# A change to a kernel

A Trainium2 kernel in Tile for eight cores. Each change is traced through the code before it is run; then its result is given, and at the end why.

## The inputs

From the reference program:

~~~python
D_MODEL = 2048
BATCH = 1
SEQ = 256
DEPTH = 1
RMS_EPS = 1e-6
ATTN_HEADS = 16
ATTN_HEAD_DIM = 128
Q_LORA = 512
KV_LORA = 256
IDX_HEADS = 16
IDX_DIM = 64
INDEX_TOPK = 256
Q_BLOCK = 128
SSM_EXPAND = 2
SSM_INNER = SSM_EXPAND * D_MODEL
SSM_HEAD_DIM = 64
SSM_HEADS = SSM_INNER // SSM_HEAD_DIM
SSM_GROUPS = 8
SSM_HEADS_PER_GROUP = SSM_HEADS // SSM_GROUPS
SSM_STATE = 128
SSM_CONV = 4
SSM_CONV_DIM = SSM_INNER + 2 * SSM_GROUPS * SSM_STATE
SSM_CHUNK = 256
PEER_HEADS = 8
PEER_NKEYS = 128
PEER_EXPERTS = PEER_NKEYS * PEER_NKEYS
PEER_KEY_DIM = 128
PEER_TOPK = 16
PEER_BLOCK = 128
IN_WIDTHS = (Q_LORA, KV_LORA, IDX_DIM, IDX_HEADS, SSM_INNER, SSM_CONV_DIM, SSM_HEADS, D_MODEL, D_MODEL)
IN_WIDTH = sum(IN_WIDTHS)
IN_OFFSETS = tuple(int(o) for o in np.cumsum(IN_WIDTHS)[:-1])
kernel_name = "hybrid_dsa_mamba2_peer_block"
~~~

## The kernel

This version passes the check below. Parts that the changes do not touch are left out, as marked.

~~~python
import ml_dtypes
import numpy as np
from concourse import bass, mybir
BF = mybir.dt.bfloat16
F32 = mybir.dt.float32
U32 = mybir.dt.uint32
ALU = mybir.AluOpType
ACT = mybir.ActivationFunctionType
AX = mybir.AxisListType
G8 = [list(range(8))]
EIGHT = ("core_a", "core_b", "hbm")
EPS = 1e-6
NEG = -1.0e30
SENT = -3.0e38
KB = 1024
# ... lines 16 to 24 left out
def _tables():
    selx = np.zeros((8, 128, 2, 4, 32), np.float32)
    nonc = np.zeros((8, 32, 256), np.float32)
    a16 = np.zeros((8, 128, 16), np.float32)
    for c in range(8):
        for tt in range(2):
# ... lines 31 to 33 left out
        a16[c] = 16 * c + np.arange(16)[None, :]
# ... lines 35 to 38 left out
    ident = np.eye(128, dtype=np.float32)
# ... lines 40 to 42 left out
    const = np.concatenate([ident, np.ones((128, 128), np.float32), fold, hm, iota], axis=1)
# ... lines 44 to 49 left out
    constb = np.concatenate([ident, 0.5 * ident, tri, tri, fold8, selrow.reshape(128, 1024)], axis=1)
    return per_core, np.ascontiguousarray(const), constb.astype(ml_dtypes.bfloat16)
def kernel(tc, ins, outs):
    nc = tc.nc
    V, S, P, T, SY = nc.vector, nc.scalar, nc.gpsimd, nc.tensor, nc.sync
    pid = nc.partition_id()
    per_core_np, const_np, constb_np = _tables()
    per_core_d = nc.inline_tensor(per_core_np, name="percore")
    const_d = nc.inline_tensor(const_np, name="constt")
    constb_d = nc.inline_tensor(constb_np, name="consttb")
    with tc.manual_schedule(engines={mybir.EngineType.PE, mybir.EngineType.DVE, mybir.EngineType.Activation, mybir.EngineType.Pool}), tc.sbuf_pool(name="small", bufs=1) as sm, tc.sbuf_pool(name="arena", bufs=1) as ar, \
            tc.psum_pool(name="pa", bufs=3) as ppa, tc.psum_pool(name="pf", bufs=5) as ppf:
        def at(shape, dtype, off, name, bufs=1):
            return ar.tile(shape, dtype, name=name, offset=off, bufs=bufs)
        def pa(shape, dtype=F32):
            return ppa.tile(shape, dtype, name="pa", tag="pa")
        def pf(shape, dtype=F32):
            return ppf.tile(shape, dtype, name="pf", tag="pf")
        def allgather(pairs, pattern="R p f -> S p R f", stream=None):
            with tc.collective(replica_groups=G8, shared_outs=[d for d, _ in pairs], sems=1, stream=stream) as cc:
                n = 0
                for d, s in pairs:
                    n += cc.remote_dma_broadcast_einops(d, s, remote_sem=cc.sems[0], repeat=pattern)
                cc.wait_inc(cc.sems[0], n, acquire=[d for d, _ in pairs])
                return cc.last_trigger
# ... lines 75 to 86 left out
        def ld(out, in_, depth=3, behind=None):
            i = SY.dma_start(out=out, in_=in_).ins
            if behind is not None:
                tc.add_manual_dep(i, behind.ins.name, SYNC, reason="behind a send")
            if chain:
                tc.add_manual_dep(i, chain[-1].name, ORDER, reason="load order")
            if len(chain) >= depth:
                tc.add_manual_dep(i, chain[-depth].name, SYNC, reason="load depth")
            chain.append(i)
            return i
        RA = Region(0, 64 * KB)
        RM = Region(152 * KB, 184 * KB)
        constb = sm.tile([128, constb_np.shape[1]], BF, name="constb")
        S.dma_start(out=constb[:, 0:256], in_=constb_d[:, 0:256])
        identb, identh = constb[:, 0:128], constb[:, 128:256]
# ... lines 102 to 105 left out
        x_d = ins["x"]
        w_in = ins["w_in"]
        for tt in range(2):
            ld(xt[tt][:], x_d[0, tt * 128:(tt + 1) * 128, :])
        vecs = sm.tile([46, 128], BF, name="vecs")
        S.dma_start(out=vecs[0:16, :], in_=ins["g_norm1"][0, :].rearrange("(k p) -> k p", p=128))
# ... lines 112 to 116 left out
        warm = sm.tile([128, 1], BF, name="warm")
        S.activation(warm[:], onesb[:], ACT.Square)
        mhalf = sm.tile([128, 8], F32, name="mhalf")
        V.memset(mhalf[:], -0.5)
# ... lines 121 to 127 stand in the diff
        hm = const[:, 288:292]
        iota = const[:, 292:420]
        cw, cb = ins["conv_w"], ins["conv_b"]
        P.dma_start(out=vecs[36:40, :], in_=cw[0, :, bass.ds(pid * 128 + 4096, 128)])
        P.dma_start(out=vecs[40:41, :], in_=cb[0:1, bass.ds(pid * 128 + 4096, 128)])
        P.dma_start(out=vecs[41:45, :], in_=cw[0, :, bass.ds(pid * 128 + 5120, 128)])
        P.dma_start(out=vecs[45:46, :], in_=cb[0:1, bass.ds(pid * 128 + 5120, 128)])
        for j in range(4):
            S.dma_start(out=vecs[16 + 4 * j:20 + 4 * j, :],
                        in_=cw[0, j, bass.ds(pid * 512, 512)].rearrange("(c p) -> c p", p=128))
# ... lines 138 to 143 stand in the diff
        SY.dma_start(out=hv[:, 0:1], in_=ins["dt_bias"][0, :].rearrange("(h o) -> h o", o=1))
# ... lines 145 to 153 stand in the diff
        V.memset(dch[:], 0.0)
        cins = [RM([128, 259], BF, f"cin{i}") for i in range(6)]
        for i in range(6):
            V.memset(cins[i][:, 0:3], 0.0)
        ths = [RM([128, 256], F32, f"th{i}") for i in range(2)]
        bct = RM([128, 2, 256], BF, "bct")
        xsT = RM([128, 4, 256], BF, "xsT")
        WG0 = RA.cur
        RA.cur += 18 * KB
        WG = Region(WG0, WG0 + 18 * KB)
# ... lines 164 to 166 left out
        cm = [RA([128, 106], F32, f"cm{tt}") for tt in range(2)]
        call = [RA([128, 848], F32, f"call{tt}") for tt in range(2)]
        wiq = RA([128, 4, 1024], BF, "wiq")
        rowv = RA([128, 512 + 256 + 128 + 128 + 512 + 8], BF, "rowv")
        wuq = RA([128, 4, 256], BF, "wuq")
# ... lines 172 to 183 stand in the diff
        xb = [pf([128, 4, 256], BF) for _ in range(4)]
        for tt in range(2):
# ... lines 186 to 191 stand in the diff
        def gmul(k):
            V.tensor_tensor(wgf[:, k], wc[:, k], g1T[:, k].unsqueeze(2).to_broadcast([128, 8, 106]), ALU.mult)
            S.copy(wgh[:, k], wgf[:, k])
        def hts(lo, hi):
            for k in range(lo, hi):
                V.tensor_scalar(hT[:, k, :], xT[:, k, :], g1T[:, k:k + 1], None, ALU.mult)
# ... lines 198 to 203 left out
        lat = [pa([128, 106]) for _ in range(2)]
# ... lines 205 to 218 left out
        def cdiags(*ii):
            for i in ii:
                for j in range(4):
                    S.activation(cdiag[:, i, j, :], identb, ACT.Identity, scale=vH[:, ccol(i, j):ccol(i, j) + 1])
# ... lines 223 to 225 left out
        rst = sm.tile([128, 2], F32, name="rst")
# ... lines 227 to 233 left out
        def bcast_mm(diag):
            b = pa([128, 256])
            for tt in range(2):
# ... lines 237 to 275 stand in the diff
                ld(wg[i][:, 8 * q:8 * q + 8, :],
                   w_in[0, 1024 * q:1024 * q + 1024, bass.ds(pid * 256 + 11152 + 2048 * i, 256)].rearrange("(k p) c -> p k c", p=128))
        nat = [120, 124, 88, 92, 96, 100, 12, 16, 20, 24, 104, 108, 112, 116, 144, 148]
        tra = [28] + nat[:15]
        uT, un = [None] * 16, [None] * 16
        def uload(j, behind=None):
            un[j] = at([128, 4, 512], BF, nat[j] * KB, f"un{j}")
            for g in range(4):
                ld(un[j][32 * g:32 * g + 32], ins["peer_u"][0, j * 128:(j + 1) * 128, 512 * g:512 * g + 512].rearrange("(m k) d -> k m d", k=32),
                   depth=8, behind=behind)
        def utrans(*jj):
            for j in jj:
                uT[j] = at([128, 8, 128, 2], BF, tra[j] * KB, f"uT{j}")
                src = un[j][:].rearrange("p m d -> p (m d)").bitcast(U32).rearrange("p (m h b i) -> p m b h i", m=4, h=2, b=8)
                dst = uT[j][:].rearrange("p b e z -> p (b e z)").bitcast(U32).rearrange("p (b m k) -> p m b k", b=8, m=4)
                for m in range(4):
                    V.transpose(dst[:, m], src[:, m])
# ... lines 293 to 297 left out
        def proj(i):
            b = pf([128, 256])
            for k in range(16):
                lw = wbc[i - 4][:, k, :] if i >= 4 else wxs[i // 2][:, k, (i % 2) * 128:(i % 2 + 1) * 128]
                T.matmul(b[:], lhsT=lw, rhs=hT[:, k, :], start=(k == 0), stop=(k == 15))
            return b
        def cin(i, b):
            V.tensor_tensor(cins[i][:, 3:259], b[:], rstb[:], ALU.mult)
        def conv(i):
            c = pf([128, 256])
            for j in range(4):
                T.matmul(c[:], lhsT=cdiag[:, i, j, :], rhs=cins[i][:, j:j + 256], start=(j == 0), stop=False)
            cc = ccol(i, 4)
            T.matmul(c[:], lhsT=vecs[:], rhs=identh[0:46, cc:cc + 1].to_broadcast([46, 256]), start=False, stop=True)
            S.activation(ths[i % 2 if i < 4 else 0][:], c[:], ACT.Tanh)
            return c
        def cout(i, c):
            V.scalar_tensor_tensor(bct[:, i - 4, :] if i >= 4 else xsT[:, i, :], ths[i % 2 if i < 4 else 0][:], 1.0, c[:], ALU.add, ALU.mult)
        p0 = proj(0)
        hvf = sm.tile([8, 4], F32, name="hvf")
# ... lines 318 to 326 left out
        rsc = sm.tile([128, 2, 2], F32, name="rsc")
        WG = Region(WG0, WG0 + 18 * KB)
        cqn = [WG([128, 512], F32, f"cqn{tt}") for tt in range(2)]
        cqs = [[WG([128, 512], BF, f"cqs{i}_{tt}") for tt in range(2)] for i in range(2)]
        ckn = [WG([128, 256], F32, f"ckn{tt}") for tt in range(2)]
# ... lines 332 to 335 left out
        for tt in range(2):
            S.activation(cj[:], call[tt][:, 0:512], ACT.Square, accum_out=ssc[:, 0, tt:tt + 1], scale=512.0 ** -0.5)
        for tt in range(2):
# ... lines 339 to 342 left out
        p1 = proj(1)
        kxp = pa([128, 256])
        for tt in range(2):
            T.transpose(kxp[:, tt * 128:(tt + 1) * 128], kx2[tt][:].rearrange("p a c -> p (a c)"), ident)
        wb = pa([128, 16])
        for tt in range(2):
            T.matmul(wb[:], lhsT=selx[:, tt, :], rhs=call[tt][:, 832:848], start=(tt == 0), stop=(tt == 1))
        for tt in range(2):
            S.activation(cj[:, 0:256], call[tt][:, 512:768], ACT.Square, accum_out=ssc[:, 1, tt:tt + 1], scale=256.0 ** -0.5)
        for tt in range(2):
            V.scalar_tensor_tensor(cqn[tt][:], call[tt][:, 0:512], rsc[:, 0, tt:tt + 1], rv["g_cq"], ALU.mult, ALU.mult)
# ... lines 354 to 356 left out
        for tt in range(2):
# ... lines 358 to 363 left out
                    T.matmul(sb[:, i, c, :], lhsT=cqs[i][tt][:, c * 128:(c + 1) * 128], rhs=selb[:, tt, :], start=(tt == 0), stop=(tt == 1))
        S.copy(kxT[0][:], kxp[:])
        V.tensor_tensor(kxT[1][:], kxp[:], kxT[0][:], ALU.subtract)
# ... lines 367 to 383 stand in the diff
            for i in range(2):
                for k in range(4):
                    T.matmul(qb[:, h, :], lhsT=wiq[:, k, h * 128:(h + 1) * 128], rhs=csT[i][:, k, :], start=(n == 0), stop=(n == 7))
# ... lines 387 to 398 stand in the diff
            z, g = i // 2, i % 2
            b = pa([128, 256])
            for n, (a, kk) in enumerate(((0, 0), (1, 0), (0, 1))):
                T.matmul(b[:], lhsT=qiT[a][64 * z:64 * z + 64, 4 * g:4 * g + 4, :].rearrange("p h q -> p (h q)"), rhs=kxT[kk][64 * z:64 * z + 64, :], start=(n == 0), stop=(n == 2))
# ... lines 403 to 421 stand in the diff
        def topk():
            for _ in range(8):
                V.max(m8[:], work[:])
                yield
                V.match_replace(work[:], m8[:], work[:], SENT)
                yield
        tk = topk()
        def step(n=1):
# ... lines 430 to 463 stand in the diff
            for i in range(2):
# ... lines 465 to 481 stand in the diff
        cbs = RM([128, 3, 128], BF, "cbs")
        S.copy(cbs[:], cbp[:])
        ex = sm.tile([128, 2, 8], F32, name="ex")
        V.tensor_tensor(ex[:, 0, :], c0b[:], dct[:, 0, 1, :], ALU.subtract)
# ... lines 486 to 538 stand in the diff
                for c in range(4):
                    T.transpose(b[:, i, c, :], cqs[i][tt][:, c * 128:(c + 1) * 128], identb)
            S.copy(cqT[0][:, :, tt * 128:(tt + 1) * 128], b[:, 0])
            V.tensor_copy(cqT[1][:, :, tt * 128:(tt + 1) * 128], b[:, 1])
        b = pa([128, 2, 256])
        for tt in range(2):
            for c in range(2):
# ... lines 546 to 552 stand in the diff
        vv = RA([128, 2, 2, 128], BF, "vv")
        rs8 = sm.tile([128, 2, 4], F32, name="rs8")
        def qkv(tt):
            qp = pa([128, 2, 128])
            n = 0
            for i in range(2):
# ... lines 559 to 565 stand in the diff
                    T.matmul(kp[:].rearrange("p j a d -> p (j a d)"), lhsT=ckT[i][:, k, tt * 128:(tt + 1) * 128], rhs=wukv[:, k, :], start=(n == 0), stop=(n == 3))
                    n += 1
            return qp, kp
        def qkss(tt, qp, kp):
            for j in range(2):
                S.activation(cj[:, 0:128], qp[:, j, :], ACT.Square, accum_out=ss8[:, tt, j:j + 1], scale=128.0 ** -0.5)
            for j in range(2):
                S.activation(cj[:, 0:128], kp[:, j, 0, :], ACT.Square, accum_out=ss8[:, tt, 2 + j:3 + j], scale=128.0 ** -0.5)
            S.copy(vv[:, tt], kp[:, :, 1, :])
            V.tensor_scalar(rs8[:, tt, :], ss8[:, tt, :], EPS, None, ALU.add)
            P.tensor_tensor(rs8[:, tt, :], rs8[:, tt, :], mhalf[:, 0:4], ALU.pow)
        def qknorm(tt, qp, kp):
            for j in range(2):
# ... lines 579 to 584 stand in the diff
        yj = RZ([128, 512], F32, "yj")
        msy = sm.tile([128, 2], F32, name="msy")
        rsy = sm.tile([128, 2], F32, name="rsy")
        RY = Region(cdiag0, cdiag0 + 6 * KB)
        ysT = [RY([128, 4, 128], BF, f"ysT{tt}") for tt in range(2)]
        yns = [RY([128, 512], BF, f"yn{tt}") for tt in range(2)]
        def yout(tt):
            yp = pf([128, 512])
            for h in range(8):
                T.matmul(yp[:, h * 64:(h + 1) * 64], lhsT=wd[tt][:, h, :], rhs=xdt[tt][:, h, :], start=(h == 0), stop=False)
            T.matmul(yp[:], lhsT=identb, rhs=xd[tt][:].rearrange("p h e -> p (h e)"), start=False, stop=True)
            return yp
        def ysq(tt):
            S.activation(yj[:], y2[tt][:], ACT.Square, accum_out=ssy[:, tt:tt + 1])
        def ypow(tt):
            V.tensor_scalar(msy[:, tt:tt + 1], ssy[:, tt:tt + 1], 1.0 / 512, EPS, ALU.mult, ALU.add)
            P.tensor_tensor(rsy[:, tt:tt + 1], msy[:, tt:tt + 1], mhalf[:, 0:1], ALU.pow)
        def ynorm(tt):
            V.scalar_tensor_tensor(yns[tt][:], y2[tt][:], rsy[:, tt:tt + 1], rv["g_ssm"], ALU.mult, ALU.mult)
        def ytrans(tt):
            b = pf([128, 4, 128], BF)
# ... lines 606 to 696 stand in the diff
            for j in range(2):
                for st in range(tt + 1):
                    T.transpose(tb[:, j, st, :], pb[tt][:, j, st * 128:(st + 1) * 128], identb)
            S.copy(pT[:, :, 0:tt + 1, :], tb[:, :, 0:tt + 1, :])
            return pT
        def attout2(tt, pT):
            ob = pa([128, 2, 128])
            for j in range(2):
# ... lines 705 to 717 stand in the diff
        for tt in range(2):
            xz = xown[:, tt, :].rearrange("p (c z) -> p z c", z=2)
            for z in range(2):
                T.transpose(xps[:, tt, z, :], xz[:, z, :], identb)
# ... lines 722 to 735 left out
        halves = [slice(128 * tt, 128 * tt + 128) for tt in range(2)]
        def oattn(tt):
            b = pf([128, 2, 128])
            for mc in range(2):
                for k in range(16):
# ... lines 741 to 747 stand in the diff
                for k in range(32):
# ... lines 749 to 754 stand in the diff
        sq = [RX([128, 2, 128], BF, f"sq{tt}") for tt in range(2)]
        s8 = [RS([8, 128], F32, f"s8_{tt}") for tt in range(2)]
        srow = [RS([1, 128], F32, f"srow{tt}") for tt in range(2)]
# ... lines 758 to 767 left out
        def wosum(tt):
            rb = pa([1, 128])
            for z in range(2):
                T.matmul(rb[:], lhsT=onesb[:], rhs=sq[tt][:, z, :], start=(z == 0), stop=(z == 1))
            S.copy(srow[tt][:], rb[:])
        with tc.collective(replica_groups=G8, shared_outs=[t[:] for t in mxall], sems=2, stream="x") as cc:
# ... lines 774 to 788 stand in the diff
                n = cc.remote_dma_broadcast_einops(xall[:, tt].rearrange("p b z t -> p b (z t)"), x1g[tt][:].rearrange("p z t -> p (z t)"), remote_sem=cc.sems[tt], repeat="R (b i) f -> S (R i) b f", sizes=dict(i=16))
                cc.wait_inc(cc.sems[tt], n, acquire=[xall[:, tt]])
# ... lines 791 to 800 stand in the diff
                cc.wait_inc(cc.sems[2 + tt], n, acquire=[s8[tt][:]])
        kb = pf([128, 2, 128], BF)
        for c in range(2):
            T.transpose(kb[:, c, :], keys[:, c, :], identb)
# ... lines 805 to 815 left out
        for tt in range(2):
# ... lines 817 to 822 left out
        for tt in range(2):
# ... lines 824 to 846 left out
        for tt in range(2):
# ... lines 848 to 941 left out
        def onehot_b(tt, gi):
            boh = at([128, 8, 128, 2], BF, 160 * KB + (gi % 2) * 4 * KB, f"boh{tt}_{gi}")
            V.tensor_tensor(boh[:], tvs(tt)[2][:, 8 * gi:8 * gi + 8, :].unsqueeze(2).to_broadcast([128, 8, 128, 2]),
                            iob[:].unsqueeze(1).to_broadcast([128, 8, 128, 2]), ALU.is_equal)
            return boh
# ... lines 947 to 1023 left out
        with tc.collective(replica_groups=G8, shared_outs=[t[:] for t in x1o], sems=1, stream="r") as cc:
            n = 0
            for tt in range(2):
                n += cc.remote_dma_broadcast_einops(x1o[tt][:], x1k[:, tt, :], remote_sem=cc.sems[0], rearrange="R (S p) f -> S p R f")
            cc.wait_inc(cc.sems[0], n, acquire=[t[:] for t in x1o])
# ... lines 1029 to 1035 left out
        def vchunk(i, q, mids=()):
# ... lines 1037 to 1046 left out
        def reduce(i):
            tt, d0, n = parts[i]
            for q in range(n):
                fb = pa([16, 512])
# ... lines 1051 to 1057 stand in the diff
                cc.wait_inc(cc.sems[i], n, acquire=[yrv[i][:]])
# ... lines 1059 to 1068 stand in the diff
            reduce(0)
            gat(0)
            vchunk(1, 1)
            a2a(1)
# ... lines 1073 to 1082 left out
        for i, (tt, d0, n) in enumerate(parts):
            SY.dma_start(out=out[0, tt * 128:(tt + 1) * 128, d0 * 512:(d0 + n) * 512], in_=fall[i][:])
~~~

## The check

Each version is built for the chip and then run in the instruction-level simulator with its race detector on. The run must end, and the outputs must be finite and agree with the reference within bounds. A version can fail by a data race, a semaphore race, a deadlock, NaN or inf, wrong values, a read of memory that it has not written, or a refusal by the build. The simulator fills memory that was never written with NaN and refuses most reads of bytes that still belong to an earlier tile. Tile gives a tile its slot at its first write; tiles of one tag take their slots in the order in which the code first writes them, while other ready work may be reordered; a deadlock over slots is found when the kernel is built.

## Change 1, to the kernel above

~~~diff
--- before.py
+++ after.py
@@ -121,7 +121,6 @@
         def wslice(off, per, n):
             return w_in[0, :, bass.ds(pid * per + off, n)].rearrange("(k p) c -> p k c", p=128)
         const = sm.tile([128, const_np.shape[1]], F32, name="const")
-        P.dma_start(out=const[:], in_=const_d[:])
         ident = const[:, 0:128]
         ones = const[:, 128:256]
         fold = const[:, 256:288]
@@ -138,6 +137,7 @@
         P.dma_start(out=vecs[32:36, :], in_=cb[0, bass.ds(pid * 512, 512)].rearrange("(c p) -> c p", p=128))
         g2b = sm.tile([128, 2], BF, name="g2b")
         P.dma_start(out=g2b[:], in_=ins["g_norm2"][0, :].rearrange("(p z) -> p z", z=2))
+        P.dma_start(out=const[:], in_=const_d[:])
         wdt = sm.tile([128, 16, 8], BF, name="wdt")
         ld(wdt[:], wslice(11088, 8, 8))
         hv = sm.tile([8, 2], BF, name="hv")
@@ -145,9 +145,7 @@
         SY.dma_start(out=hv[:, 1:2], in_=ins["a_log"][0, :].rearrange("(h o) -> h o", o=1))
         wxs = [at([128, 16, 256], BF, 64 * KB + i * 8 * KB, f"wxs{i}") for i in range(2)]
         ld(wxs[0][:], wslice(4944, 512, 256))
-        ld(constb[:, 256:1552], constb_d[:, 256:1552])
         wbc = [at([128, 16, 128], BF, (80 + 4 * i) * KB, f"wbc{i}") for i in range(2)]
-        ld(wbc[0][:], wslice(9040, 128, 128))
         cdiag0 = RM.cur
         cdiag = RM([128, 6, 4, 128], BF, "cdiag")
         dch = RM([128, 256], BF, "dch")
@@ -172,12 +170,21 @@
         wukv = RA([128, 2, 512], BF, "wukv")
         dcmo = RA.cur
         dcm = RA([8, 4, 256], F32, "dcm")
+        percore = sm.tile([128, per_core_np.shape[2]], F32, name="percore")
+        ld(percore[:], per_core_d[bass.ds(pid, 1), :, :].rearrange("a p f -> (a p) f"))
+        selx = percore[:, 0:256].rearrange("p (t m) -> p t m", t=2)
+        a16 = percore[:, 256:272]
+        nonc = percore[0:32, 272:528]
+        rv = {}
+        o = 0
+        for nm, n in (("g_cq", 512), ("g_ckv", 256), ("g_qn", 128), ("g_kn", 128), ("g_ssm", 512), ("d_skip", 8)):
+            ld(rowv[:, o:o + n], ins[nm][0:1, :].to_broadcast([128, n]), depth=4)
+            rv[nm] = rowv[:, o:o + n]
+            o += n
+        ld(wbc[0][:], wslice(9040, 128, 128))
         xT = at([128, 16, 256], BF, 136 * KB, "xT")
         hT = at([128, 16, 256], BF, 144 * KB, "hT")
         gps = pa([128, 16], BF)
-        T.transpose(gps[:], vecs[0:16, :], identb[0:16, 0:16])
-        g1T = sm.tile([128, 16], F32, name="g1T")
-        V.tensor_copy(g1T[:], gps[:])
         junk = at([128, 2048], BF, 88 * KB, "junk")
         junk2 = at([128, 2048], BF, 92 * KB, "junk2")
         ssq = sm.tile([128, 2], F32, name="ssq")
@@ -186,6 +193,9 @@
             for k in range(16):
                 T.transpose(xb[k // 4][:, k % 4, tt * 128:(tt + 1) * 128], xt[tt][:, k * 128:(k + 1) * 128], identb)
             if tt == 0:
+                T.transpose(gps[:], vecs[0:16, :], identb[0:16, 0:16])
+                g1T = sm.tile([128, 16], F32, name="g1T")
+                V.tensor_copy(g1T[:], gps[:])
                 S.activation(junk[:], xt[0][:], ACT.Square, accum_out=ssq[:, 0:1])
         for q in range(4):
             (S.copy if q % 2 == 0 else V.tensor_copy)(xT[:, 4 * q:4 * q + 4, :], xb[q][:])
@@ -237,39 +247,29 @@
                 T.matmul(b[:, tt * 128:(tt + 1) * 128], lhsT=ones, rhs=diag[:, tt, :], start=True, stop=True)
             return b
         dg = bcast_diag(rst)
-        hts(8, 13)
-        for tt in range(2):
-            V.tensor_scalar(cm[tt][:], lat[tt][:], rst[:, tt:tt + 1], None, ALU.mult)
-        sent = allgather([(call[tt][:].rearrange("p (r c) -> p r c", r=8), cm[tt][:]) for tt in range(2)])
+        hts(8, 10)
+        for tt in range(2):
+            gate_e1 = V.tensor_scalar(cm[tt][:], lat[tt][:], rst[:, tt:tt + 1], None, ALU.mult)
+        allgather([(call[tt][:].rearrange("p (r c) -> p r c", r=8), cm[tt][:]) for tt in range(2)])
         rbp = bcast_mm(dg)
         rstb = sm.tile([128, 256], F32, name="rstb")
-        hts(13, 16)
+        hts(10, 16)
         V.tensor_copy(rstb[:], rbp[:])
         rsth = sm.tile([128, 2], F32, name="rsth")
         V.tensor_scalar(rsth[:], rst[:], 0.5, None, ALU.mult)
-        percore = sm.tile([128, per_core_np.shape[2]], F32, name="percore")
-        ld(percore[:], per_core_d[bass.ds(pid, 1), :, :].rearrange("a p f -> (a p) f"), behind=sent)
-        selx = percore[:, 0:256].rearrange("p (t m) -> p t m", t=2)
-        a16 = percore[:, 256:272]
-        nonc = percore[0:32, 272:528]
-        rv = {}
-        o = 0
-        for nm, n in (("g_cq", 512), ("g_ckv", 256), ("g_qn", 128), ("g_kn", 128), ("g_ssm", 512), ("d_skip", 8)):
-            ld(rowv[:, o:o + n], ins[nm][0:1, :].to_broadcast([128, n]), depth=4)
-            rv[nm] = rowv[:, o:o + n]
-            o += n
         for q in range(2):
-            ld(wiq[:, 2 * q:2 * q + 2, :], ins["w_iq"][0, 256 * q:256 * q + 256, :].rearrange("(k p) c -> p k c", p=128))
+            ld(wiq[:, 2 * q:2 * q + 2, :], ins["w_iq"][0, 256 * q:256 * q + 256, :].rearrange("(k p) c -> p k c", p=128), behind=gate_e1 if q == 0 else None)
+        ld(constb[:, 256:1552], constb_d[:, 256:1552])
         ld(wbc[1][:], wslice(9040 + 1024, 128, 128))
         ld(wxs[1][:], wslice(4944 + 256, 512, 256))
+        ld(wuq[:], ins["w_uq"][0].rearrange("(k p) c -> p k c", p=128))
+        ld(wukv[:], ins["w_ukv"][0].rearrange("(k p) c -> p k c", p=128))
+        xown = RM([128, 2, 256], BF, "xown")
+        ld(xown[:], x_d[0, :, bass.ds(pid * 256, 256)].rearrange("(t p) c -> p t c", p=128))
         wz = at([128, 16, 512], BF, 88 * KB, "wz")
         for i in range(4):
             ld(wz[:, 4 * i:4 * i + 4, :],
                w_in[0, 512 * i:512 * i + 512, bass.ds(pid * 512 + 848, 512)].rearrange("(k p) c -> p k c", p=128))
-        ld(wuq[:], ins["w_uq"][0].rearrange("(k p) c -> p k c", p=128))
-        ld(wukv[:], ins["w_ukv"][0].rearrange("(k p) c -> p k c", p=128))
-        xown = RM([128, 2, 256], BF, "xown")
-        ld(xown[:], x_d[0, :, bass.ds(pid * 256, 256)].rearrange("(t p) c -> p t c", p=128))
         wg = [at([128, 16, 256], BF, (104 + 8 * i) * KB, f"wgate{i}") for i in range(2)]
         for i in range(2):
             for q in range(2):
@@ -367,17 +367,17 @@
         csT = [RA([128, 4, 32], BF, f"csT{i}") for i in range(2)]
         S.copy(csT[0][:], sb[:, 0])
         V.tensor_copy(csT[1][:], sb[:, 1])
-        cin(1, p1)
-        c0 = conv(0)
         S.activation(dcm[:, 2, :], dcm[:, 1, :], ACT.Abs, bias=hvf[:, 0:1])
         S.activation(dcm[:, 2, :], dcm[:, 2, :], ACT.Exp, scale=-1.0)
+        S.activation(dcm[:, 2, :], dcm[:, 2, :], ACT.Ln, bias=1.0)
+        cin(1, p1)
+        V.tensor_scalar(dcm[:, 3, :], dcm[:, 1, :], hvf[:, 0:1], 0.0, ALU.add, ALU.max)
         cin(4, p4)
         wm = sm.tile([128, 2, 2, 4], F32, name="wm")
         for z in range(2):
             V.tensor_tensor(wm[:, z], wb[:].rearrange("p (g a z) -> p z g a", g=2, a=4)[:, z], hm.unsqueeze(1).to_broadcast([128, 2, 4]), ALU.mult)
         w4 = sm.tile([128, 4], F32, name="w4")
         V.tensor_reduce(w4[:], wm[:].rearrange("p z g a -> p (z g) a"), AX.X, ALU.add)
-        cout(0, c0)
         qb = pa([128, 8, 32])
         for h in range(8):
             n = 0
@@ -387,12 +387,13 @@
                     n += 1
         V.tensor_scalar(rsc[:, 1], ssc[:, 1], EPS, None, ALU.add)
         P.tensor_tensor(rsc[:, 1], rsc[:, 1], mhalf[:, 0:2], ALU.pow)
-        V.tensor_scalar(dcm[:, 3, :], dcm[:, 1, :], hvf[:, 0:1], 0.0, ALU.add, ALU.max)
+        V.tensor_tensor(dcm[:, 0, :], dcm[:, 2, :], dcm[:, 3, :], ALU.add)
+        V.tensor_scalar(dcm[:, 2, :], dcm[:, 0, :], hvf[:, 2:3], -1.0, ALU.mult, ALU.mult)
+        V.memset(dcm[:, 3, :], 1.0)
         qiT = [RA([128, 8, 32], BF, f"qiT{i}") for i in range(2)]
         S.copy(qiT[0][:], qb[:])
         V.tensor_tensor(qiT[1][:], qb[:], qiT[0][:], ALU.subtract)
-        S.activation(dcm[:, 2, :], dcm[:, 2, :], ACT.Ln, bias=1.0)
-        cdiags(2, 3)
+        c0 = conv(0)
         rls = [RA([128, 256], F32, f"rl{i}") for i in range(2)]
         scp = pa([32, 256])
         def ilogits(i):
@@ -403,19 +404,32 @@
             V.tensor_scalar(rls[i % 2][:], b[:], 0.0, w4[:, i:i + 1], ALU.max, ALU.mult)
         def ifold(i):
             T.matmul(scp[:], lhsT=fold, rhs=rls[i % 2][:], start=(i == 0), stop=(i == 3))
+        V.tensor_tensor_scan(dcm[:, 1, :], dcm[:, 3, :], dcm[:, 2, :], 0.0, ALU.mult, ALU.add)
         ilogits(0)
         ilogits(1)
-        p5 = proj(5)
+        c1 = conv(1)
+        V.tensor_copy(dch[0:8, :], dcm[:, 1, :])
         ifold(0)
         ilogits(2)
+        V.tensor_tensor(dcm[:, 2, :], dcm[:, 1, :], dch[0:8, :], ALU.subtract)
         ifold(1)
         ilogits(3)
-        V.tensor_tensor(dcm[:, 0, :], dcm[:, 2, :], dcm[:, 3, :], ALU.add)
-        V.tensor_scalar(dcm[:, 2, :], dcm[:, 0, :], hvf[:, 2:3], -1.0, ALU.mult, ALU.mult)
-        cin(5, p5)
-        c4 = conv(4)
+        cout(0, c0)
+        V.tensor_copy(dch[32:40, :], dcm[:, 2, :])
+        dps = pf([128, 2, 2, 8])
+        for tt in range(2):
+            for w in range(2):
+                T.transpose(dps[:, tt, w, :], dcm[:, w, tt * 128:(tt + 1) * 128], ident[0:8, 0:8])
+        p5 = proj(5)
         ifold(2)
         ifold(3)
+        cout(1, c1)
+        V.tensor_tensor(dch[64:72, :], dcm[:, 2, :], dch[32:40, :], ALU.subtract)
+        dct = sm.tile([128, 2, 2, 8], F32, name="dct")
+        V.tensor_copy(dct[:], dps[:])
+        c4 = conv(4)
+        cin(5, p5)
+        cdiags(2, 3)
         work = RA([32, 256], F32, "work")
         V.scalar_tensor_tensor(work[:], nonc, NEG, scp[:], ALU.mult, ALU.add)
         m8 = sm.tile([32, 8], F32, name="m8")
@@ -430,34 +444,11 @@
             for _ in range(n):
                 next(tk, None)
         step()
-        V.memset(dcm[:, 3, :], 1.0)
-        step()
-        V.tensor_tensor_scan(dcm[:, 1, :], dcm[:, 3, :], dcm[:, 2, :], 0.0, ALU.mult, ALU.add)
-        step()
-        V.tensor_copy(dch[0:8, :], dcm[:, 1, :])
-        c1 = conv(1)
         cout(4, c4)
         step()
-        V.tensor_tensor(dcm[:, 2, :], dcm[:, 1, :], dch[0:8, :], ALU.subtract)
         c5 = conv(5)
-        step()
-        V.tensor_copy(dch[32:40, :], dcm[:, 2, :])
-        cout(1, c1)
-        step()
-        V.tensor_tensor(dch[64:72, :], dcm[:, 2, :], dch[32:40, :], ALU.subtract)
-        cout(5, c5)
-        p2 = proj(2)
-        dps = pf([128, 2, 2, 8])
-        for tt in range(2):
-            for w in range(2):
-                T.transpose(dps[:, tt, w, :], dcm[:, w, tt * 128:(tt + 1) * 128], ident[0:8, 0:8])
-        dct = sm.tile([128, 2, 2, 8], F32, name="dct")
-        step()
-        V.tensor_copy(dct[:], dps[:])
         c0b = sm.tile([128, 8], F32, name="c0b")
         dif = at([128, 2, 8, 128], F32, 128 * KB, "dif")
-        step()
-        cin(2, p2)
         dec = at([128, 2, 8, 128], BF, 136 * KB, "dec")
         for hp in range(4):
             b = pf([128, 2, 256])
@@ -465,17 +456,17 @@
                 T.matmul(b[:, i, :], lhsT=selrow[0:72, 2 * hp + i, :], rhs=dch[0:72, :], start=True, stop=False)
                 T.matmul(b[:, i, :], lhsT=identb, rhs=tri2, start=False, stop=True)
             if hp == 1:
-                p3 = proj(3)
+                p2 = proj(2)
             V.tensor_copy(c0b[:, 2 * hp:2 * hp + 2], b[:, :, 127])
             V.tensor_tensor(dif[:, :, 2 * hp:2 * hp + 2, :].rearrange("p t h u -> p h t u"), b[:].rearrange("p h (t u) -> p h t u", t=2),
                             dct[:, :, 1, 2 * hp:2 * hp + 2].rearrange("p t h -> p h t").unsqueeze(3).to_broadcast([128, 2, 2, 128]), ALU.subtract)
             step()
             S.activation(dec[:, :, 2 * hp:2 * hp + 2, :], dif[:, :, 2 * hp:2 * hp + 2, :], ACT.Exp)
+            if hp == 0:
+                cout(5, c5)
             if hp == 2:
-                cin(3, p3)
-                step()
-        c2 = conv(2)
-        c3 = conv(3)
+                cin(2, p2)
+        p3 = proj(3)
         cbp = pf([128, 3, 128])
         for i, (s, t) in enumerate(((0, 0), (1, 1), (0, 1))):
             T.matmul(cbp[:, i, :], lhsT=bct[:, 0, s * 128:(s + 1) * 128], rhs=bct[:, 1, t * 128:(t + 1) * 128], start=True, stop=True)
@@ -486,53 +477,12 @@
         V.tensor_tensor(ex[:, 1, :], dct[:, 1, 1, :], c0b[:], ALU.subtract)
         S.activation(ex[:], ex[:], ACT.Exp)
         step()
-        cout(2, c2)
+        for tt in range(2):
+            V.scalar_tensor_tensor(ckn[tt][:], call[tt][:, 512:768], rsc[:, 1, tt:tt + 1], rv["g_ckv"], ALU.mult, ALU.mult)
+        c2 = conv(2)
         step()
-        cout(3, c3)
-        V.tensor_tensor(ex[:, 0, :], ex[:, 0, :], dct[:, 0, 0, :], ALU.mult)
-        wd = [RM([128, 8, 128], BF, f"wd{tt}") for tt in range(2)]
-        for tt in range(2):
-            V.tensor_tensor(wd[tt][:], dec[:, tt], cbs[:, tt:tt + 1, :].to_broadcast([128, 8, 128]), ALU.mult)
-            step()
-        step(16)
-        m01 = RA([32, 256], BF, "m01")
-        V.scalar_tensor_tensor(m01[:], work[:], -2.0e38, nonc, ALU.is_ge, ALU.max)
-        mall = sm.tile([128, 2, 256], BF, name="mall")
-        allgather([(mall[:, tt, :], m01[16 * tt:16 * tt + 16, :]) for tt in range(2)], "R p f -> S (R p) f")
-        wos = at([128, 32, 256], BF, 64 * KB, "wos")
-        for q in range(4):
-            ld(wos[:, 8 * q:8 * q + 8, :], ins["w_o_ssm"][0, 1024 * q:1024 * q + 1024, :].rearrange("(k p) c -> p k c", p=128))
-        for j in range(2, 6):
-            uload(j)
-        zth = RM([128, 512], F32, "zth")
-        z2 = [RM([128, 512], F32, f"z2_{tt}") for tt in range(2)]
-        def zproj(tt):
-            zp = pf([128, 512])
-            for k in range(16):
-                T.matmul(zp[:], lhsT=hT[:, k, tt * 128:(tt + 1) * 128], rhs=wz[:, k, :], start=(k == 0), stop=(k == 15))
-            return zp
-        def zgate(tt, zp):
-            S.activation(zth[:], zp[:], ACT.Tanh, scale=rsth[:, tt:tt + 1])
-            V.scalar_tensor_tensor(z2[tt][:], zth[:], 1.0, zp[:], ALU.add, ALU.mult)
-        zp0 = zproj(0)
-        xtok = [RM([128, 8, 64], BF, f"xtok{st}") for st in range(2)]
-        xdt = [at([128, 8, 64], BF, (140 + st) * KB, f"xdt{st}") for st in range(3)]
-        xd = [RM([128, 8, 64], BF, f"xd{st}") for st in range(2)]
-        for st in range(2):
-            xp = pf([128, 512], BF)
-            for c in range(4):
-                T.transpose(xp[:, c * 128:(c + 1) * 128], xsT[:, c, st * 128:(st + 1) * 128], identb)
-            S.copy(xtok[st][:].rearrange("p h e -> p (h e)"), xp[:])
-        for tt in range(2):
-            V.scalar_tensor_tensor(ckn[tt][:], call[tt][:, 512:768], rsc[:, 1, tt:tt + 1], rv["g_ckv"], ALU.mult, ALU.mult)
-        for st in range(2):
-            V.tensor_tensor(xdt[st][:], xtok[st][:], dct[:, st, 0, :].unsqueeze(2).to_broadcast([128, 8, 64]), ALU.mult)
-            P.tensor_tensor(xd[st][:], xtok[st][:], rv["d_skip"].unsqueeze(2).to_broadcast([128, 8, 64]), ALU.mult)
-        zgate(0, zp0)
-        V.tensor_tensor(xdt[2][:], xtok[0][:], ex[:, 0, :].unsqueeze(2).to_broadcast([128, 8, 64]), ALU.mult)
-        gq = sm.tile([128, 128], F32, name="gq")
-        V.tensor_scalar(gq[:], rv["g_qn"], 128.0 ** -0.5, None, ALU.mult)
-        zp1 = zproj(1)
+        cin(3, p3)
+        step()
         for tt in range(2):
             b = pa([128, 2, 4, 128], BF)
             for i in range(2):
@@ -546,7 +496,15 @@
                 T.transpose(b[:, c, tt * 128:(tt + 1) * 128], ckn[tt][:, c * 128:(c + 1) * 128], ident)
         S.copy(ckT[0][:], b[:])
         V.tensor_tensor(ckT[1][:], b[:], ckT[0][:], ALU.subtract)
-        zgate(1, zp1)
+        step()
+        cout(2, c2)
+        step()
+        c3 = conv(3)
+        gq = sm.tile([128, 128], F32, name="gq")
+        V.tensor_scalar(gq[:], rv["g_qn"], 128.0 ** -0.5, None, ALU.mult)
+        V.tensor_tensor(ex[:, 0, :], ex[:, 0, :], dct[:, 0, 0, :], ALU.mult)
+        step()
+        cout(3, c3)
         ss8 = sm.tile([128, 2, 4], F32, name="ss8")
         qkn0 = RA.cur
         qkn = [RA([128, 4, 128], F32, f"qkn{tt}") for tt in range(2)]
@@ -559,7 +517,7 @@
                 for k in range(4):
                     T.matmul(qp[:].rearrange("p j d -> p (j d)"), lhsT=cqT[i][:, k, tt * 128:(tt + 1) * 128], rhs=wuq[:, k, :], start=(n == 0), stop=(n == 7))
                     n += 1
-            kp = pa([128, 2, 2, 128])
+            kp = pf([128, 2, 2, 128])
             n = 0
             for i in range(2):
                 for k in range(2):
@@ -579,6 +537,52 @@
                 V.scalar_tensor_tensor(qkn[tt][:, j, :], qp[:, j, :], rs8[:, tt, j:j + 1], gq[:], ALU.mult, ALU.mult)
             for j in range(2):
                 V.scalar_tensor_tensor(qkn[tt][:, 2 + j, :], kp[:, j, 0, :], rs8[:, tt, 2 + j:3 + j], rv["g_kn"], ALU.mult, ALU.mult)
+        qk0 = qkv(0)
+        step()
+        wd = [RM([128, 8, 128], BF, f"wd{tt}") for tt in range(2)]
+        V.tensor_tensor(wd[0][:], dec[:, 0], cbs[:, 0:1, :].to_broadcast([128, 8, 128]), ALU.mult)
+        step()
+        qk1 = qkv(1)
+        V.tensor_tensor(wd[1][:], dec[:, 1], cbs[:, 1:2, :].to_broadcast([128, 8, 128]), ALU.mult)
+        step()
+        qkss(0, *qk0)
+        step(16)
+        m01 = RA([32, 256], BF, "m01")
+        V.scalar_tensor_tensor(m01[:], work[:], -2.0e38, nonc, ALU.is_ge, ALU.max)
+        mall = sm.tile([128, 2, 256], BF, name="mall")
+        allgather([(mall[:, tt, :], m01[16 * tt:16 * tt + 16, :]) for tt in range(2)], "R p f -> S (R p) f")
+        qknorm(0, *qk0)
+        wos = at([128, 32, 256], BF, 64 * KB, "wos")
+        for q in range(4):
+            ld(wos[:, 8 * q:8 * q + 8, :], ins["w_o_ssm"][0, 1024 * q:1024 * q + 1024, :].rearrange("(k p) c -> p k c", p=128))
+        zth = RM([128, 512], F32, "zth")
+        z2 = [RM([128, 512], F32, f"z2_{tt}") for tt in range(2)]
+        def zproj(tt):
+            zp = pf([128, 512])
+            for k in range(16):
+                T.matmul(zp[:], lhsT=hT[:, k, tt * 128:(tt + 1) * 128], rhs=wz[:, k, :], start=(k == 0), stop=(k == 15))
+            return zp
+        def zgate(tt, zp):
+            S.activation(zth[:], zp[:], ACT.Tanh, scale=rsth[:, tt:tt + 1])
+            V.scalar_tensor_tensor(z2[tt][:], zth[:], 1.0, zp[:], ALU.add, ALU.mult)
+        thg = at([128, 4, 256], F32, 60 * KB, "thg")
+        def gate(i):
+            b = pf([128, 256])
+            for k in range(16):
+                T.matmul(b[:], lhsT=wg[i // 2][:, k, (i % 2) * 128:(i % 2 + 1) * 128], rhs=hT[:, k, :], start=(k == 0), stop=(k == 15))
+            return b
+        def gtanh(i, b):
+            V.tensor_tensor(thg[:, i, :], b[:], rstb[:], ALU.mult)
+            S.activation(thg[:, i, :], thg[:, i, :], ACT.Tanh, scale=0.5)
+        qkT = [RA([128, 4, 256], BF, f"qkT{i}") for i in range(2)]
+        assert RA.cur <= 60 * KB, RA.cur / KB
+        def qkt(w):
+            b = pa([128, 2, 256])
+            for j in range(2):
+                for tt in range(2):
+                    T.transpose(b[:, j, tt * 128:(tt + 1) * 128], qkn[tt][:, 2 * w + j, :], ident)
+            S.copy(qkT[0][:, 2 * w:2 * w + 2, :], b[:])
+            V.tensor_tensor(qkT[1][:, 2 * w:2 * w + 2, :], b[:], qkT[0][:, 2 * w:2 * w + 2, :], ALU.subtract)
         ssy = sm.tile([128, 2], F32, name="ssy")
         RZ = Region(128 * KB, 136 * KB)
         y2 = [RZ([128, 512], F32, f"y2_{tt}") for tt in range(2)]
@@ -606,91 +610,10 @@
             for c in range(4):
                 T.transpose(b[:, c, :], yns[tt][:, c * 128:(c + 1) * 128], identb)
             S.copy(ysT[tt][:], b[:])
-        qk0 = qkv(0)
-        yp0 = yout(0)
-        qkss(0, *qk0)
-        V.scalar_tensor_tensor(y2[0][:], z2[0][:], rsth[:, 0:1], yp0[:], ALU.mult, ALU.mult)
-        ysq(0)
-        qk1 = qkv(1)
-        for j in range(6, 10):
-            uload(j)
-        keys = sm.tile([128, 2, 128], BF, name="keys")
-        ld(keys[:], ins["peer_keys"][0, 0].rearrange("c k d -> k c d"))
-        ypow(0)
-        yp1 = yout(1)
-        op = pf([128, 8, 64])
-        T.matmul(op[:].rearrange("p h e -> p (h e)"), lhsT=cbs[:, 2, :], rhs=xdt[2][:].rearrange("p h e -> p (h e)"), start=True, stop=True)
-        qknorm(0, *qk0)
-        ynorm(0)
-        qkss(1, *qk1)
-        yo = at([128, 8, 64], F32, dcmo, "yo")
-        yof = yo[:].rearrange("p h e -> p (h e)")
-        V.tensor_tensor(yo[:], op[:], ex[:, 1, :].unsqueeze(2).to_broadcast([128, 8, 64]), ALU.mult)
-        V.tensor_tensor(yof, yof, yp1[:], ALU.add)
-        qknorm(1, *qk1)
-        V.scalar_tensor_tensor(y2[1][:], z2[1][:], rsth[:, 1:2], yof, ALU.mult, ALU.mult)
-        ysq(1)
-        ypow(1)
-        thg = at([128, 4, 256], F32, 60 * KB, "thg")
-        def gate(i):
-            b = pf([128, 256])
-            for k in range(16):
-                T.matmul(b[:], lhsT=wg[i // 2][:, k, (i % 2) * 128:(i % 2 + 1) * 128], rhs=hT[:, k, :], start=(k == 0), stop=(k == 15))
-            return b
-        def gtanh(i, b):
-            V.tensor_tensor(thg[:, i, :], b[:], rstb[:], ALU.mult)
-            S.activation(thg[:, i, :], thg[:, i, :], ACT.Tanh, scale=0.5)
-        qkT = [RA([128, 4, 256], BF, f"qkT{i}") for i in range(2)]
-        assert RA.cur <= 60 * KB, RA.cur / KB
-        def qkt(w):
-            b = pa([128, 2, 256])
-            for j in range(2):
-                for tt in range(2):
-                    T.transpose(b[:, j, tt * 128:(tt + 1) * 128], qkn[tt][:, 2 * w + j, :], ident)
-            S.copy(qkT[0][:, 2 * w:2 * w + 2, :], b[:])
-            V.tensor_tensor(qkT[1][:, 2 * w:2 * w + 2, :], b[:], qkT[0][:, 2 * w:2 * w + 2, :], ALU.subtract)
-        sall = at([128, 8, 2, 4, 128], BF, 128 * KB, "sall")
-        with tc.collective(replica_groups=G8, shared_outs=[sall[:, :, tt] for tt in range(2)], sems=2, stream="m") as cc:
-            def e3(tt):
-                n = cc.remote_dma_broadcast_einops(sall[:, :, tt].rearrange("p r c t -> p r (c t)"), ysT[tt][:].rearrange("p c t -> p (c t)"),
-                                                   remote_sem=cc.sems[tt], repeat="R p f -> S p R f")
-                cc.wait_inc(cc.sems[tt], n, acquire=[sall[:, :, tt]])
-            g0 = gate(0)
-            ytrans(0)
-            e3(0)
-            ynorm(1)
-            gtanh(0, g0)
-            qkt(0)
-            qkt(1)
-            g1 = gate(1)
-            ytrans(1)
-            e3(1)
-            sent = cc.last_trigger
-        gtanh(1, g1)
         atT = sm.tile([128, 2, 256], BF, name="atT")
-        lgb = []
-        for tt in range(2):
-            sl = 128 * (tt + 1)
-            b = pa([128, 2, 256])
-            for j in range(2):
-                for n, (a, kk) in enumerate(((0, 0), (1, 0), (0, 1))):
-                    T.matmul(b[:, j, 0:sl], lhsT=qkT[a][:, j, tt * 128:(tt + 1) * 128], rhs=qkT[kk][:, 2 + j, 0:sl], start=(n == 0), stop=(n == 2))
-            lgb.append(b)
         lg = [at([128, 2, 256], F32, qkn0 + tt * 2 * KB, f"lg{tt}") for tt in range(2)]
         pb = [at([128, 2, 256], BF, WG0 + (10 + tt) * KB, f"pb{tt}") for tt in range(2)]
         mx = [sm.tile([128, 3, 2], F32, name=f"mx{tt}") for tt in range(2)]
-        for tt in range(2):
-            sl = 128 * (tt + 1)
-            V.scalar_tensor_tensor(lg[tt][:, :, 0:sl], mall[:, tt:tt + 1, 0:sl].to_broadcast([128, 2, sl]), NEG, lgb[tt][:, :, 0:sl], ALU.mult, ALU.add)
-            V.tensor_reduce(mx[tt][:, 0, :], lg[tt][:, :, 0:sl], AX.X, ALU.max, negate=True)
-            for j in range(2):
-                S.activation(lg[tt][:, j, 0:sl], lg[tt][:, j, 0:sl], ACT.Exp, bias=mx[tt][:, 0, j:j + 1], accum_out=mx[tt][:, 1, j:j + 1])
-        for tt in range(2):
-            sl = 128 * (tt + 1)
-            V.reciprocal(mx[tt][:, 2, :], mx[tt][:, 1, :])
-            for j in range(2):
-                V.tensor_scalar(pb[tt][:, j, 0:sl], lg[tt][:, j, 0:sl], mx[tt][:, 2, j:j + 1], None, ALU.mult)
-        g2_ = gate(2)
         def attout(tt):
             pT = at([128, 2, 2, 128], BF, WG0 + (8 + tt) * KB, f"pT{tt}")
             tb = pa([128, 2, 2, 128], BF)
@@ -705,13 +628,87 @@
                 for st in range(tt + 1):
                     T.matmul(ob[:, j, :], lhsT=vv[:, st, j, :], rhs=pT[:, j, st, :], start=(st == 0), stop=(st == tt))
             V.tensor_copy(atT[:, :, tt * 128:(tt + 1) * 128], ob[:])
+        zp0 = zproj(0)
+        qkss(1, *qk1)
+        xtok = [RM([128, 8, 64], BF, f"xtok{st}") for st in range(2)]
+        xdt = [at([128, 8, 64], BF, (140 + st) * KB, f"xdt{st}") for st in range(3)]
+        xd = [RM([128, 8, 64], BF, f"xd{st}") for st in range(2)]
+        for st in range(2):
+            xp = pf([128, 512], BF)
+            for c in range(4):
+                T.transpose(xp[:, c * 128:(c + 1) * 128], xsT[:, c, st * 128:(st + 1) * 128], identb)
+            S.copy(xtok[st][:].rearrange("p h e -> p (h e)"), xp[:])
+        qknorm(1, *qk1)
+        for st in range(2):
+            V.tensor_tensor(xdt[st][:], xtok[st][:], dct[:, st, 0, :].unsqueeze(2).to_broadcast([128, 8, 64]), ALU.mult)
+            P.tensor_tensor(xd[st][:], xtok[st][:], rv["d_skip"].unsqueeze(2).to_broadcast([128, 8, 64]), ALU.mult)
+        V.tensor_tensor(xdt[2][:], xtok[0][:], ex[:, 0, :].unsqueeze(2).to_broadcast([128, 8, 64]), ALU.mult)
+        zp1 = zproj(1)
+        for j in range(2, 10):
+            uload(j)
+        keys = sm.tile([128, 2, 128], BF, name="keys")
+        ld(keys[:], ins["peer_keys"][0, 0].rearrange("c k d -> k c d"))
+        qkt(0)
+        qkt(1)
+        zgate(0, zp0)
+        yp0 = yout(0)
+        lgb = []
+        for tt in range(2):
+            sl = 128 * (tt + 1)
+            b = pa([128, 2, 256])
+            for j in range(2):
+                for n, (a, kk) in enumerate(((0, 0), (1, 0), (0, 1))):
+                    T.matmul(b[:, j, 0:sl], lhsT=qkT[a][:, j, tt * 128:(tt + 1) * 128], rhs=qkT[kk][:, 2 + j, 0:sl], start=(n == 0), stop=(n == 2))
+            lgb.append(b)
+        zgate(1, zp1)
+        V.scalar_tensor_tensor(y2[0][:], z2[0][:], rsth[:, 0:1], yp0[:], ALU.mult, ALU.mult)
+        ysq(0)
+        yp1 = yout(1)
+        op = pf([128, 8, 64])
+        T.matmul(op[:].rearrange("p h e -> p (h e)"), lhsT=cbs[:, 2, :], rhs=xdt[2][:].rearrange("p h e -> p (h e)"), start=True, stop=True)
+        g0 = gate(0)
+        for tt in range(2):
+            sl = 128 * (tt + 1)
+            V.scalar_tensor_tensor(lg[tt][:, :, 0:sl], mall[:, tt:tt + 1, 0:sl].to_broadcast([128, 2, sl]), NEG, lgb[tt][:, :, 0:sl], ALU.mult, ALU.add)
+            V.tensor_reduce(mx[tt][:, 0, :], lg[tt][:, :, 0:sl], AX.X, ALU.max, negate=True)
+            for j in range(2):
+                S.activation(lg[tt][:, j, 0:sl], lg[tt][:, j, 0:sl], ACT.Exp, bias=mx[tt][:, 0, j:j + 1], accum_out=mx[tt][:, 1, j:j + 1])
+        ypow(0)
+        yo = at([128, 8, 64], F32, dcmo, "yo")
+        yof = yo[:].rearrange("p h e -> p (h e)")
+        V.tensor_tensor(yo[:], op[:], ex[:, 1, :].unsqueeze(2).to_broadcast([128, 8, 64]), ALU.mult)
+        for tt in range(2):
+            sl = 128 * (tt + 1)
+            V.reciprocal(mx[tt][:, 2, :], mx[tt][:, 1, :])
+            for j in range(2):
+                V.tensor_scalar(pb[tt][:, j, 0:sl], lg[tt][:, j, 0:sl], mx[tt][:, 2, j:j + 1], None, ALU.mult)
+        V.tensor_tensor(yof, yof, yp1[:], ALU.add)
+        V.scalar_tensor_tensor(y2[1][:], z2[1][:], rsth[:, 1:2], yof, ALU.mult, ALU.mult)
+        ysq(1)
+        ynorm(0)
+        g1 = gate(1)
         pT0, pT1 = attout(0), attout(1)
-        gtanh(2, g2_)
-        g3 = gate(3)
-        attout2(0, pT0)
-        attout2(1, pT1)
+        gtanh(0, g0)
+        ypow(1)
+        sall = at([128, 8, 2, 4, 128], BF, 128 * KB, "sall")
+        with tc.collective(replica_groups=G8, shared_outs=[sall[:, :, tt] for tt in range(2)], sems=2, stream="m") as cc:
+            def e3(tt):
+                n = cc.remote_dma_broadcast_einops(sall[:, :, tt].rearrange("p r c t -> p r (c t)"), ysT[tt][:].rearrange("p c t -> p (c t)"),
+                                                   remote_sem=cc.sems[tt], repeat="R p f -> S p R f")
+                cc.wait_inc(cc.sems[tt], n, acquire=[sall[:, :, tt]])
+            ytrans(0)
+            e3(0)
+            attout2(0, pT0)
+            attout2(1, pT1)
+            ynorm(1)
+            gtanh(1, g1)
+            g2_ = gate(2)
+            ytrans(1)
+            e3(1)
         aall = at([128, 8, 512], BF, WG0, "aall")
         asent = allgather([(aall[:], atT[:].rearrange("p j t -> p (j t)"))])
+        g3 = gate(3)
+        gtanh(2, g2_)
         gtanh(3, g3)
         xTown = sm.tile([128, 2, 2, 128], BF, name="xTown")
         xps = pf([128, 2, 2, 128], BF)
@@ -741,7 +738,6 @@
                     T.matmul(b[:, mc, :], lhsT=woa[:, k, mc * 128:(mc + 1) * 128], rhs=aall[:, k // 2, (k % 2) * 256 + 128 * tt:(k % 2) * 256 + 128 * tt + 128], start=(k == 0), stop=(k == 15))
             tg = thg[:, 0:2, halves[tt]]
             V.scalar_tensor_tensor(tg, tg, 1.0, b[:], ALU.add, ALU.mult)
-            V.tensor_tensor(mix[tt][:], thg[:, 2:4, halves[tt]], tg, ALU.add)
         def ossm(tt):
             b = pf([128, 2, 128])
             for mc in range(2):
@@ -749,6 +745,7 @@
                     T.matmul(b[:, mc, :], lhsT=wos[:, k, mc * 128:(mc + 1) * 128], rhs=sall[:, k // 4, tt, k % 4, :], start=(k == 0), stop=(k == 31))
             tg = thg[:, 2:4, halves[tt]]
             V.scalar_tensor_tensor(tg, tg, 1.0, b[:], ALU.add, ALU.mult)
+            V.tensor_tensor(mix[tt][:], thg[:, 0:2, halves[tt]], tg, ALU.add)
         mix = [RX([128, 2, 128], BF, f"mix{tt}") for tt in range(2)]
         x1T = [sm.tile([128, 2, 128], F32, name=f"x1T{tt}") for tt in range(2)]
         x1g = [RX([128, 2, 128], BF, f"x1g{tt}") for tt in range(2)]
@@ -774,15 +771,15 @@
             def e4(tt):
                 n = cc.remote_dma_broadcast_einops(mxall[tt][:].rearrange("p r m t -> p r (m t)"), mix[tt][:].rearrange("p m t -> p (m t)"), remote_sem=cc.sems[tt], repeat="R p f -> S p R f")
                 cc.wait_inc(cc.sems[tt], n, acquire=[mxall[tt][:]])
-            utrans(0, 1, 2)
+            utrans(0, 1)
+            oattn(0)
+            utrans(2)
+            oattn(1)
+            utrans(3, 4)
             ossm(0)
-            utrans(3)
-            oattn(0)
             e4(0)
-            utrans(4, 5)
+            utrans(5, 6)
             ossm(1)
-            utrans(6)
-            oattn(1)
             e4(1)
         with tc.collective(replica_groups=G8, shared_outs=[xall[:, tt] for tt in range(2)] + [t[:] for t in s8], sems=4, stream="y") as cc:
             def e5(tt):
@@ -791,10 +788,10 @@
             wo(0)
             e5(0)
             utrans(7, 8)
-            wosum(0)
             wo(1)
             e5(1)
             sent = cc.last_trigger
+            wosum(0)
             wosum(1)
             for tt in range(2):
                 n = cc.remote_dma_broadcast_einops(s8[tt][:], srow[tt][:], remote_sem=cc.sems[2 + tt], repeat="R p f -> S (R p) f")
@@ -1051,7 +1048,12 @@
                 T.matmul(fb[:], lhsT=fold8, rhs=yrv[i][:, q * 512:q * 512 + 512], start=True, stop=True)
                 V.tensor_tensor(fin[i][:, q * 512:q * 512 + 512], fb[:], x1o[tt][:].rearrange("p r f -> p (r f)")[:, (d0 + q) * 512:(d0 + q + 1) * 512], ALU.add)
         def g1m(gi):
-            return lambda: gates16(1, gi, onehot_b(1, gi))
+            def go():
+                gates16(1, gi, bohs[gi])
+                if gi + 2 < 8:
+                    bohs[gi + 2] = onehot_b(1, gi + 2)
+            return go
+        bohs = {gi: onehot_b(1, gi) for gi in range(2)}
         with tc.collective(replica_groups=G8, shared_outs=[t[:] for t in yrv + fall], sems=8, stream="v") as cc:
             def a2a(i):
                 n = cc.remote_dma_broadcast_einops(yrv[i][:], ysn[i][:], remote_sem=cc.sems[i], rearrange="R (S p) f -> S (R p) f")
@@ -1059,10 +1061,10 @@
             def gat(i):
                 n = cc.remote_dma_broadcast_einops(fall[i][:], fin[i][:], remote_sem=cc.sems[4 + i], repeat="R p f -> S (R p) f")
                 cc.wait_inc(cc.sems[4 + i], n, acquire=[fall[i][:]])
-            vchunk(0, 0, ((8, g1m(0)),))
-            vchunk(0, 1, ((0, g1m(1)), (5, g1m(2)), (10, g1m(3))))
-            vchunk(0, 2, ((0, g1m(4)), (5, g1m(5)), (10, g1m(6))))
-            vchunk(0, 3, ((0, g1m(7)),))
+            vchunk(0, 0, ((8, g1m(0)), (13, g1m(1))))
+            vchunk(0, 1, ((4, g1m(2)), (9, g1m(3)), (14, g1m(4))))
+            vchunk(0, 2, ((4, g1m(5)), (9, g1m(6)), (14, g1m(7))))
+            vchunk(0, 3)
             finish_gates(1)
             a2a(0)
             vchunk(1, 0)
~~~

### Trace

1. The hunks in order.
- The `const` load moves later on the Pool queue.
- The upper `constb`, `wbc[0]`, `percore` and `rowv` loads change places in the `ld` chain.
- The `gps`/`g1T` work enters the `tt == 0` branch.
- `hts` is split 8-10 and 10-16. `gate_e1` becomes the `behind` of the first `wiq` load, and `percore` loses its `behind=sent`. `wuq`, `wukv` and `xown` load before `wz`.
- The dt chain over `dcm`/`dch` moves up. `conv(0..5)`, `cin`, `cout` and `cdiags(2, 3)` are reordered (tag pf, `ths`).
- `p2`, `p3` and `c2`, `c3` move. `ckn`, `cqT`/`ckT`, `qkv` and `qkss` come before the mask gather, with `kp` now in pf.
- z, gate, softmax and y work are interleaved differently. Collective "m" encloses `attout2`. `uload(2..9)` becomes one loop.
- `oattn` precedes `ossm`, and the `mix` sum moves into `ossm`. `wosum(0)` moves behind `e5(1)`.
- `bohs` holds one-hots two groups ahead (160 to 168 KB), with new mids.

2. Early loads. Does anything read `const` between its old and new place? The printed lines there only slice it (`hm`, `iota`) and load `vecs`, `g2b`. The first printed reads, `ones` in `bcast_mm` and `ident`, come much later. `constb[:, 256:1552]` holds tri, fold8 and selrow. Its first printed reader is the `hp` loop, and `identb`/`identh` lie in columns 0 to 255. `g1T` is written before `gmul` and `hts` are issued. Closed.

3. `behind=gate_e1 if q == 0 else None` uses `behind.ins.name`. `V.tensor_scalar` returns an issued instruction, as `SY.dma_start(...).ins` does. The edge runs from DVE to a load. `cm` needs `lat` and `rst`, which rest on loads earlier in the chain than `wiq`, and `wbc[0]` and `rowv` now stand ahead of it. No cycle. Where `xt` lies is left out, so an overlap with the earlier `rowv` cannot be tested.

4. dt chain. Row 2 takes Abs, Exp, Ln; row 3 takes max(x + b, 0). Row 0 is their sum, row 2 becomes the scaled value, row 3 becomes 1.0, and the scan writes row 1. `max` reads row 1 before the scan overwrites it. `dch[0:8]` is row 1 rounded; row 2 becomes the remainder; `dch[32:40]` and `dch[64:72]` follow. `dps` transposes rows 0 and 1, both final by then. `dch[64:72]` is issued before the `hp` matmuls read `dch[0:72]`. Values are unchanged.

The subtract has inputs starting at partitions 0 and 32. The Trainium skill describes a hang between such a VectorE instruction and a later one when nothing waits or holds. Tile inserts that wait outside critical sections, so the moved neighbours do not matter.

5. `ths`. The order is conv0 (ths0), conv1 (ths1), cout0, cout1, conv4 (ths0), cout4, conv5 (ths0), cout5, conv2 (ths0), cout2, conv3 (ths1), cout3. Each write follows the previous reader of that buffer in code order. `cin(5)` precedes conv5, `cin(2)` precedes conv2, `cin(3)` precedes conv3. `cdiags(2, 3)` precedes conv2. The diagonals for 0, 1, 4, 5 are not in a printed call, but any such call lies in left-out lines before `cin(1)`, so ahead of all convs. `bct` is complete when `cout(5)` runs at hp 0, before `cbp`.

6. pf, five slots: can more than five be live in code order? c0, c1; then c1, dps, p5; then p5, c4. c5 with b0; p2 with b1, then b2; p3 with cbp, then c2. c3 alone. kp0, kp1; after `qknorm(0)`, kp1, zp0, xp0, xp1 at most, which is four. zp0, zp1; zp1, yp0; then yp1, op, g0 (three). g0, g1; g1 with the `ytrans` tile; g2_ with its `ytrans` tile; g2_, g3. The maximum is four, and each freeing reader precedes the sixth write. `kp` is 2 x 2 x 128 x 4 = 2048 bytes, exactly one bank.

7. pa, three slots. `ilogits(0)`, `ilogits(1)`, then `scp` at `ifold(0)`: three. `ilogits(2)` reuses the first, already read by `rls`. Then the cqT tiles and the ckT tile, evacuated at once. qp0 and qp1 are both live until `qknorm(0)`, with no other pa tile between `qkv(1)` and `qknorm(1)`. `qkt` twice, then two `lgb`, both read by the `lg` writes before `attout`. Then `tb`, `tb`, `ob`, `ob`. No slot cycle. In `rls`, the third `ilogits` writes buffer 0 after `ifold(0)`, the fourth writes buffer 1 after `ifold(1)`.

8. Top-k. The generator yields 16 times. The scattered `step()` calls followed by `step(16)` exhaust it before `m01`. PE, ACT and Pool work between does not touch `work`. On Pool, the pow for `rs8` of tile 0 precedes the gather, and `qknorm(0)` needs only that.

9. Regions. RM allocation keeps cbs, wd, zth, z2, xtok, xd in order. RA puts `m01` after `qkn` and `vv`, with the same total, and the 60 KB assertion still stands. `lg[tt]` covers `qkn[tt]` exactly (2 KB each); both `qkt` calls read `qkn` first. `yo` over `dcm`: `dps` has read `dcm`. `y2` over `dif`: the Exps are issued earlier. `un[2..5]` over `wz` (88 to 104 KB): `zproj(1)` now precedes them in code, safer than before. `un[6..9]` at 12 to 28 KB follow the `wiq` and `call` reads. `wos` over `wxs`: proj(3) comes first.

10. Collective "m". `sall` spans 128 to 144 KB, over `y2`, `dec` and `xdt`. Can its readiness wait for `ynorm(1)`, issued inside the collective, in a circle? `ynorm(1)` needs `y2[1]` and `rsy[1]`; `ypow(1)` on Pool is issued before the collective. Ahead of `ynorm(1)` on DVE now stand the `atT` copies, which need `ob`, `pT` and `vv`, none dependent on `sall`. The softmax needs `mall`, whose send is earlier on every core. Nothing closes a circle.

11. `mix`. `oattn` overwrites `thg[:, 0:2]`, `ossm` overwrites `thg[:, 2:4]` and then adds both halves. Calls are oattn(0), oattn(1), ossm(0), e4(0), ossm(1), e4(1), so each `mix` is complete before its send. `utrans` still goes 0 to 8 in order, each `uT[j]` from `uT[1]` on landing on `un[j-1]` already consumed. `wosum` reads `sq` after `wo`, and `srow` is sent after both.

12. `bohs`. Groups 0 and 1 are built up front. `go` runs `gates16(1, gi, bohs[gi])` and only then writes group gi + 2 into the same 4 KB. Trip 0 gives group 2, trip 5 gives group 7, trips 6 and 7 add nothing. Mids 8, 13; 4, 9, 14; 4, 9, 14 run groups 0 to 7 before `finish_gates(1)`. Mids up to 14 need at least 15 positions in `vchunk`; the body is left out, and 2048 experts per core in 128-blocks gives 16. What else used 160 to 168 KB just before is left out too.

13. Were the removed `sent` names needed? The one in "m" is followed by `asent`, and a later one is set in collective "y". Lines 722 to 735 and 758 to 767 are left out, so a use there cannot be excluded; no printed line uses the removed one outside `percore`.

14. Weighing: slots, `ths`, regions and values all close. The riskiest new access is the `sall` arrival over `y2[1]` with DVE work put ahead of `ynorm(1)`; it closes on `ypow(1)` being issued before the collective and on `attout2` not depending on `sall`. The remaining doubt rests on lines left out. The forecast is a pass.

Verdict before the run: it passes the check (chance of passing: 80 in 100).

### Result

The version passed the check.

## Why change 1 passed

A near version produced NaN or inf:

~~~text
concourse.bass_interp.WorkerFailure: Worker process crashed during simulation: 1 (exit code 1), 2 (exit code 1), 3 (exit code 1), 4 (exit code 1), 5 (exit code 1), 6 (exit code 1), 7 (exit code 1), 8 (exit code 1)
Worker 1 raised bass_rust.NonfiniteError: pa_1007 has 32768 nan elements, 50%
(The other workers' errors are in this exception's `raised`, and on stderr.)
~~~

From that version to this one:

~~~diff
--- before.py
+++ after.py
@@ -639,5 +639,4 @@
                 T.transpose(xp[:, c * 128:(c + 1) * 128], xsT[:, c, st * 128:(st + 1) * 128], identb)
             S.copy(xtok[st][:].rearrange("p h e -> p (h e)"), xp[:])
-        qkt(0)
         qknorm(1, *qk1)
         for st in range(2):
@@ -650,4 +649,5 @@
         keys = sm.tile([128, 2, 128], BF, name="keys")
         ld(keys[:], ins["peer_keys"][0, 0].rearrange("c k d -> k c d"))
+        qkt(0)
         qkt(1)
         zgate(0, zp0)
~~~

The place that could most easily break is the moved query/key path. `qkt(w)` is called by kind, not by tile: its inner `for tt in range(2)` transposes `qkn[tt][:, 2 * w + j, :]`, so even `qkt(0)` reads both `qkn[0]` and `qkn[1]`. Only `qknorm(tt, ...)` writes those tiles. Tile derives dependencies from the order of the code, so a read written ahead of its producer is not held back for it.

Here `qknorm(0, *qk0)` follows the mask gather, `qknorm(1, *qk1)` follows the `xtok` copies, and `qkt(0)` and `qkt(1)` come after `ld(keys[:], ...)`. Both tiles are therefore complete at the first transpose.

The near version differs only in having `qkt(0)` just before `qknorm(1, *qk1)`. Its message fits exactly. The `pa` tile of `qkt` is `[128, 2, 256]`, 65536 elements. The columns taken from `qkn[1]` are 128 × 2 × 128 = 32768, the 50% reported as NaN, which is what the simulator puts in memory never written. The message names no line, but the one-line move leaves no other candidate. The rule comes from the code and the simulator's fill. In the kernel before the change, `qknorm(1, *qk1)` likewise stood before both `qkt` calls.

On a chip. No chip run of this version is shown, and a pass in the simulator leaves that open.

The trace in hindsight. The forecast was right. Recounted, one detail of step 1 is too wide: only `qkss(0, *qk0)` comes before the mask gather, while `qkss(1, *qk1)` stands after it, behind `zproj(0)`. No later step rests on that detail. The trace does not name the deciding order, though: step 9 sets the `qkt` reads only against the later `lg` overwrite ("both `qkt` calls read `qkn` first"), and step 7 places `qknorm(1)` only for the `pa` slots. That `qknorm(1)` must precede `qkt(0)`, because `qkt(0)` reads both tiles, is not stated. Step 14 took the `sall` arrival as the riskiest access; that closes as well.

Steps 3, 5, 12 and 13 leaned on left-out lines: where `xt` lies, the earlier `cdiags` calls, the body of `vchunk`, other users of 160 to 168 KB, and uses of `sent`. The pass settles these for the simulator.

To carry over. When calls are reordered around a helper that loops over all token tiles inside, list every tile that it reads and check that each tile's writer stands earlier in the code; an index such as `w` may choose query or key rather than a tile.
